# A change to a kernel

A Trainium2 kernel in Tile. Each change is traced through the code before it is run; then its result is given, and at the end why.

## The reference

~~~python
import jax, jax.numpy as jnp
from jax import lax
import numpy as np
D_MODEL = 1024
BATCH = 1
SEQ = 1024
DEPTH = 1
CHUNK = 64
MIX_WIDTH = D_MODEL
POOL_WIDTH = MIX_WIDTH // 2
POOL_WINDOWS = (2, 4, 8, 16)
POOL_GROUPS = len(POOL_WINDOWS)
POOL_GROUP_DIM = POOL_WIDTH // POOL_GROUPS
HGRN_WIDTH = MIX_WIDTH - POOL_WIDTH
HGRN_EXPAND = 128
HGRN_HEADS = HGRN_WIDTH // HGRN_EXPAND
HGRN_DK = HGRN_EXPAND
HGRN_DV = HGRN_WIDTH // HGRN_HEADS
IN_COLS = POOL_WIDTH + 4 * HGRN_WIDTH
D_FF = 2816
CONV_WIDTH = 3
LN_EPS = 1e-5
RMS_EPS = 1e-6
ALPHA = (2.0 * DEPTH) ** 0.25
BETA = (8.0 * DEPTH) ** -0.25
kernel_name = "hymba_pool_hgrn2_deepnorm_block"
def layer_norm(x, g, b):
    xf = x.astype(jnp.float32)
    mu = jnp.mean(xf, axis=-1, keepdims=True)
    var = jnp.mean(jnp.square(xf - mu), axis=-1, keepdims=True)
    y = (xf - mu) * lax.rsqrt(var + LN_EPS)
    return (y * g + b).astype(x.dtype)
def pool_mixer(xp, pool_w, pool_scale):
    B, T, _ = xp.shape
    xf = xp.astype(jnp.float32)
    cs0 = jnp.pad(jnp.cumsum(xf, axis=1), ((0, 0), (1, 0), (0, 0)))
    pos = jnp.arange(1, T + 1, dtype=jnp.float32)
    outs = []
    for gi, w in enumerate(POOL_WINDOWS):
        sl = slice(gi * POOL_GROUP_DIM, (gi + 1) * POOL_GROUP_DIM)
        c = cs0[..., sl]
        lagged = jnp.pad(c, ((0, 0), (w - 1, 0), (0, 0)))[:, :T]
        mean = (c[:, 1:] - lagged) / jnp.minimum(pos, float(w))[None, :, None]
        d = (mean - xf[..., sl]).astype(xp.dtype)
        outs.append(jnp.einsum('btc,cd->btd', d, pool_w[gi]))
    return jnp.concatenate(outs, axis=-1) * pool_scale
def hgrn2_mixer(q, f_pre, i, g, lb, gnorm_w):
    B, T, _ = q.shape
    nC = T // CHUNK
    H = HGRN_HEADS
    lbf = lb.astype(jnp.float32)
    forget = lbf + (1.0 - lbf) * jax.nn.sigmoid(f_pre.astype(jnp.float32))
    log_f = jnp.log(forget)
    k = 1.0 - forget
    qf = jax.nn.silu(q.astype(jnp.float32))
    def to_chunks(t, d):
        return t.astype(jnp.float32).reshape(B, nC, CHUNK, H, d).transpose(1, 0, 3, 2, 4)
    qh, lfh, kh = to_chunks(qf, HGRN_DK), to_chunks(log_f, HGRN_DK), to_chunks(k, HGRN_DK)
    vh = to_chunks(i, HGRN_DV)
    causal = jnp.tril(jnp.ones((CHUNK, CHUNK), dtype=bool))
    def step(S, inp):
        qc, lfc, kc, vc = inp
        b = jnp.cumsum(lfc, axis=2)
        diff = b[:, :, :, None, :] - b[:, :, None, :, :]
        decay = jnp.exp(jnp.where(causal[:, :, None], diff, -jnp.inf))
        scores = jnp.einsum('bhtd,bhsd,bhtsd->bhts', qc, kc, decay)
        o = jnp.einsum('bhts,bhse->bhte', scores, vc) \
            + jnp.einsum('bhtd,bhde->bhte', qc * jnp.exp(b), S)
        b_last = b[:, :, -1:, :]
        S = jnp.exp(b_last)[:, :, 0, :, None] * S \
            + jnp.einsum('bhsd,bhse->bhde', kc * jnp.exp(b_last - b), vc)
        return S, o
    S0 = jnp.zeros((B, H, HGRN_DK, HGRN_DV), jnp.float32)
    _, o = lax.scan(step, S0, (qh, lfh, kh, vh))
    o = o.transpose(1, 0, 3, 2, 4).reshape(B, T, H, HGRN_DV)
    o = o * lax.rsqrt(jnp.mean(jnp.square(o), axis=-1, keepdims=True) + RMS_EPS) * gnorm_w
    o = o * jax.nn.silu(g.astype(jnp.float32).reshape(B, T, H, HGRN_DV))
    return o.reshape(B, T, HGRN_WIDTH).astype(q.dtype)
def conv_gated_mlp(h, w_up, conv_w, conv_b, w_down):
    u = jnp.einsum('btd,df->btf', h, w_up)
    T = u.shape[1]
    up = jnp.pad(u, ((0, 0), (CONV_WIDTH - 1, 0), (0, 0)))
    uc = conv_b + sum(conv_w[j] * up[:, j:j + T] for j in range(CONV_WIDTH))
    a, v = jnp.split(uc, 2, axis=-1)
    return jnp.einsum('btf,fd->btd', jax.nn.gelu(a) * v, w_down)
def setup_inputs(seed: int = 0) -> dict:
    key = jax.random.key(seed)
    ks = jax.random.split(key, 16)
    n = jax.random.normal
    f32 = jnp.float32
    return {
        "x": n(ks[0], (BATCH, SEQ, D_MODEL), f32),
        "w_in": n(ks[1], (DEPTH, D_MODEL, IN_COLS), f32) * D_MODEL ** -0.5,
        "pool_w": n(ks[2], (DEPTH, POOL_GROUPS, POOL_GROUP_DIM, POOL_GROUP_DIM), f32) * POOL_GROUP_DIM ** -0.5,
        "pool_scale": 1.0 + 0.02 * n(ks[3], (DEPTH, POOL_WIDTH), f32),
        "hgrn_lb": n(ks[4], (DEPTH + 1, HGRN_WIDTH), f32),
        "hgrn_gnorm": 1.0 + 0.02 * n(ks[5], (DEPTH, HGRN_DV), f32),
        "w_out": n(ks[6], (DEPTH, MIX_WIDTH, D_MODEL), f32) * (MIX_WIDTH ** -0.5 * BETA),
        "ln1_g": 1.0 + 0.02 * n(ks[7], (DEPTH, D_MODEL), f32),
        "ln1_b": 0.02 * n(ks[8], (DEPTH, D_MODEL), f32),
        "w_up": n(ks[9], (DEPTH, D_MODEL, 2 * D_FF), f32) * D_MODEL ** -0.5,
        "conv_w": n(ks[10], (DEPTH, CONV_WIDTH, 2 * D_FF), f32) * CONV_WIDTH ** -0.5,
        "conv_b": 0.02 * n(ks[11], (DEPTH, 2 * D_FF), f32),
        "w_down": n(ks[12], (DEPTH, D_FF, D_MODEL), f32) * (D_FF ** -0.5 * BETA),
        "ln2_g": 1.0 + 0.02 * n(ks[13], (DEPTH, D_MODEL), f32),
        "ln2_b": 0.02 * n(ks[14], (DEPTH, D_MODEL), f32),
    }
def reference(x, w_in, pool_w, pool_scale, hgrn_lb, hgrn_gnorm, w_out, ln1_g, ln1_b,
              w_up, conv_w, conv_b, w_down, ln2_g, ln2_b):
    lb_all = jnp.cumsum(jax.nn.softmax(hgrn_lb.astype(jnp.float32), axis=0), axis=0)
    splits = [POOL_WIDTH, POOL_WIDTH + HGRN_WIDTH, POOL_WIDTH + 2 * HGRN_WIDTH,
              POOL_WIDTH + 3 * HGRN_WIDTH]
    h = x
    for l in range(DEPTH):
        proj = jnp.einsum('btd,dc->btc', h, w_in[l])
        xp, q, f_pre, i, g = jnp.split(proj, splits, axis=-1)
        y_a = pool_mixer(xp, pool_w[l], pool_scale[l])
        y_b = hgrn2_mixer(q, f_pre, i, g, lb_all[l], hgrn_gnorm[l])
        mix = jnp.einsum('btc,cd->btd', jnp.concatenate([y_a, y_b], axis=-1), w_out[l])
        h = layer_norm(ALPHA * h + mix, ln1_g[l], ln1_b[l])
        ffn = conv_gated_mlp(h, w_up[l], conv_w[l], conv_b[l], w_down[l])
        h = layer_norm(ALPHA * h + ffn, ln2_g[l], ln2_b[l])
    return h
_first_inputs = setup_inputs
def setup_inputs(seed=0):
    import zlib
    import numpy as np
    out = dict(_first_inputs(seed))
    spreads = {}
    factors = {'pool_scale': 8.0,
     'hgrn_lb': 2.865,
     'hgrn_gnorm': 8.0,
     'ln1_g': 2.728,
     'ln1_b': 2.846,
     'conv_b': 6.511,
     'ln2_g': 2.739,
     'ln2_b': 2.874}
    for name, (base, spread) in spreads.items():
        noise = np.random.default_rng([zlib.crc32(name.encode()), seed]).standard_normal(out[name].shape)
        drawn = base * np.exp(spread * noise) if base else spread * noise
        out[name] = __import__('jax').numpy.asarray(drawn.astype(out[name].dtype))
    for name, factor in factors.items():
        out[name] = (out[name] * factor).astype(out[name].dtype)
    return out
_narrow_inputs = setup_inputs
def setup_inputs(seed=0):
    out = dict(_narrow_inputs(seed))
    wider = {'pool_scale': 3.52, 'hgrn_gnorm': 4.19, 'ln2_g': 3.08, 'ln2_b': 3.08}
    for name, times in wider.items():
        mean = out[name].mean()
        out[name] = (mean + times * (out[name] - mean)).astype(out[name].dtype)
    return out
_drawn_inputs = setup_inputs
def setup_inputs(seed=0):
    import zlib
    import numpy as np
    out = dict(_drawn_inputs(seed))
    spreads = {}
    factors = {}
    for name, (base, spread) in spreads.items():
        noise = np.random.default_rng([zlib.crc32(name.encode()), seed]).standard_normal(out[name].shape)
        drawn = base * np.exp(spread * noise) if base else spread * noise
        out[name] = __import__('jax').numpy.asarray(drawn.astype(out[name].dtype))
    for name, factor in factors.items():
        out[name] = (out[name] * factor).astype(out[name].dtype)
    return out
~~~

## The kernel

This version passes the check below.

~~~python
from contextlib import ExitStack
import numpy as np
import concourse.bass as bass
import concourse.tile as tile
from concourse import mybir
from concourse._compat import with_exitstack
F32 = mybir.dt.float32
F32R = mybir.dt.float32r
U8 = mybir.dt.uint8
BF16 = mybir.dt.bfloat16
AF = mybir.ActivationFunctionType
ALU = mybir.AluOpType
AX = mybir.AxisListType
P = 128
T = 1024
D = 1024
KT = D // P
NH = 4
CW = 512
NC = T // P
NL = 7
DFF = 2816
NF = DFF // P
GRP = (2,) + (4,) * 5
ALPHA = 2.0 ** 0.25
LN_EPS = 1e-5
RMS_EPS = 1e-6
PK_LB, PK_PS, PK_CW, PK_CB, PK_IC = 0, 8, 12, 12 + 6 * NF, 12 + 8 * NF
PK_GN = PK_IC + 64
PK_LN = PK_GN + 1
PK_N = PK_LN + 2 * KT
SCRATCH = 1024
SPLIT = 5
SPREAD = (1, 3, 5, 6)
WARM = 16
GAPS = (8, 1.0, 4.5, 4, 7, 3.5, 9)
@with_exitstack
def block_kernel(ctx: ExitStack, tc: tile.TileContext, x, xT, w_ct, w_i, pool_w, w_out, w_up, w_down, pk, rows, masks, ident, out):
    nc = tc.nc
    V, A, G, PE = nc.vector, nc.scalar, nc.gpsimd, nc.tensor
    const = ctx.enter_context(tc.tile_pool(name="const", bufs=1))
    lnp = ctx.enter_context(tc.tile_pool(name="lnp", bufs=1))
    small = ctx.enter_context(tc.tile_pool(name="small", bufs=4))
    rawp = ctx.enter_context(tc.tile_pool(name="rawp", bufs=3))
    big = ctx.enter_context(tc.tile_pool(name="big", bufs=1))
    wp = ctx.enter_context(tc.tile_pool(name="wp", bufs=5))
    ps = ctx.enter_context(tc.tile_pool(name="ps", bufs=4, space=bass.MemoryType.PSUM))
    def unit():
        return ps.tile([P, 1024], F32, tag="u", name="u")
    def raw(src, pieces=1):
        r = rawp.tile([P, 1024], F32, tag="raw", name="raw")
        c = 1024 // pieces
        for i in range(pieces):
            nc.sync.dma_start(out=r[:, i * c:(i + 1) * c], in_=src[:, i * c:(i + 1) * c])
        return r
    def split(r, h, l):
        A.activation(out=h, in_=r, func=AF.Copy)
        V.tensor_tensor(out=l, in0=r, in1=h.bitcast(F32), op=ALU.subtract)
    def wpair():
        return wp.tile([P, 1024], F32R, tag="wh", name="wh"), wp.tile([P, 1024], F32R, tag="wl", name="wl")
    def weight(src, pieces=1):
        r = raw(src, pieces)
        h, l = wpair()
        c = 1024 // pieces
        for i in range(pieces):
            s = slice(i * c, (i + 1) * c)
            split(r[:, s], h[:, s], l[:, s])
        return h, l
    halves, whole = [slice(0, 512), slice(512, 1024)], slice(0, 1024)
    def mm3(o, ah, al, bh, bl, start, stop, **kw):
        PE.matmul(o, lhsT=ah, rhs=bh, start=start, stop=False, **kw)
        PE.matmul(o, lhsT=ah, rhs=bl, start=False, stop=False, **kw)
        PE.matmul(o, lhsT=al, rhs=bh, start=False, stop=stop, **kw)
    clock = [0.0]
    sides = []
    def tick(us):
        clock[0] += us
    def side(gen):
        sides.append([clock[0], gen])
    def pump(drain=False):
        while True:
            due = [s for s in sides if drain or s[0] <= clock[0]]
            if not due:
                return
            s = min(due, key=lambda e: e[0])
            try:
                s[0] = max(s[0], clock[0]) + next(s[1])
            except StopIteration:
                sides.remove(s)
    pkt = const.tile([P, PK_N], F32, name="pkt")
    identt = const.tile([P, P], F32, name="identt")
    onest = const.tile([P, P], F32R, name="onest")
    maskt = const.tile([P, NL, 512], U8, name="maskt")
    lbt = const.tile([P, 2, NH], F32, name="lbt")
    epst = const.tile([P, 2], F32, name="epst")
    bh = big.tile([P, KT, T], F32R, name="bh")
    bl = big.tile([P, KT, T], F32R, name="bl")
    hgp = tc.tile_pool(name="hgp", bufs=1)
    hg = hgp.__enter__()
    sets = [[hg.tile([P, 1024], F32, name=f"hg{i}_{j}") for j in range(5)] for i in range(2)]
    kmt = [lnp.tile([P, 1024], F32, tag=n, name=f"km{n}") for n in "gb"]
    yo = [hg.tile([P, 1024], F32, name=f"yo{j}") for j in range(NH)]
    vt = [hg.tile([P, 2, CW], F32, name=f"vt{j}") for j in range(4)]
    def proj_c(u, w, k, n):
        ns = slice(n * 512, (n + 1) * 512)
        ks = slice(k * P, (k + 1) * P)
        mm3(u[:, ns], w[0][:, ks], w[1][:, ks], bh[:, k, ns], bl[:, k, ns], k == 0, k == KT - 1)
    def proj_tile(w, k_outer=False):
        u = unit()
        kn = [(k, n) for k in range(KT) for n in range(2)] if k_outer else [(k, n) for n in range(2) for k in range(KT)]
        for k, n in kn:
            proj_c(u, w, k, n)
            tick(0.65)
            pump()
        return u
    def proj_i(ws):
        for tp in range(4):
            u = unit()
            for hf in range(2):
                ts = slice((2 * tp + hf) * P, (2 * tp + hf + 1) * P)
                o = u[:, hf * 512:(hf + 1) * 512]
                for k in range(KT):
                    ks = slice((k % 2) * 512, (k % 2 + 1) * 512)
                    wh, wl = ws[k // 2]
                    mm3(o, bh[:, k, ts], bl[:, k, ts], wh[:, ks], wl[:, ks], k == 0, k == KT - 1)
                    tick(0.65)
                    pump()
            A.activation(out=vt[tp], in_=u.rearrange("p (a b) -> p a b", a=2), func=AF.Copy)
            done.add(("v", tp))
    done = set()
    def col(c):
        return c // 2 * P + c % 2 * 512
    def vchunk(c, hs):
        j = c // 2 + c % 2 * 4
        return vt[j // 2][:, j % 2, hs]
    def view(t, off, *dims):
        return bass.AP(tensor=t.tensor, offset=off, ap=[[1024, P], *dims])
    def natural(ap, e):
        v = ap.rearrange("p (q e t) -> p q e t", e=2, t=P)[:, :, e, :]
        return v[:, :, ::-1] if e else v
    def stored(ap, e):
        return ap[:, e * 512:(e + 1) * 512].rearrange("p (q t) -> p q t", t=P)
    sumh, suml = (hg.tile([P, 1024], F32R, name=n) for n in ("sumh", "suml"))
    def sums_split(v):
        while "sum" in done:
            yield 0.5
        done.add("sum")
        split(v, sumh, suml)
    def sums():
        done.remove("sum")
        u = unit()
        for n in range(2):
            PE.matmul(u[:, halves[n]], lhsT=onest, rhs=sumh[:, halves[n]], start=True, stop=False)
            PE.matmul(u[:, halves[n]], lhsT=onest, rhs=suml[:, halves[n]], start=False, stop=True)
        tick(0.9)
        return u
    def hgrn_head(h, uf, uq):
        while h >= 2 and ("o", h - 2) not in done:
            yield 0.5
        F, K, Q, QF, sc = sets[h % 2]
        A.activation(out=F, in_=uf, func=AF.Sigmoid)
        V.tensor_scalar(out=F, in0=F, scalar1=lbt[:, 1, h:h + 1], scalar2=lbt[:, 0, h:h + 1], op0=ALU.mult, op1=ALU.add)
        V.tensor_scalar(out=K, in0=F, scalar1=-1.0, scalar2=1.0, op0=ALU.mult, op1=ALU.add)
        A.activation(out=Q, in_=uq, func=AF.Sigmoid)
        V.tensor_tensor(out=Q, in0=uq, in1=Q, op=ALU.mult)
        V.tensor_tensor(out=QF, in0=Q, in1=F, op=ALU.mult)
        V.tensor_tensor(out=Q, in0=Q, in1=K, op=ALU.mult)
        G.memset(sc, 0.0)
        yield GAPS[0] if h else GAPS[6]
        for lv in range(NL):
            hh = 1 << lv
            nb = 256 // hh
            def first(t, run=1, n=None):
                return view(t, 0, [512 + hh, 2], [2 * hh, nb], [run, n or hh])
            def second(t, run=1, n=None):
                return view(t, hh, [512 - hh, 2], [2 * hh, nb], [run, n or hh])
            km = kmt[h % 2][:, halves[lv % 2]]
            A.activation(out=km.rearrange("p (b o t) -> p o b t", o=2, t=hh), in_=first(K), func=AF.Copy)
            yield GAPS[1]
            ul = unit()
            for p in range(4):
                PE.matmul(ul[:, p * P:(p + 1) * P], lhsT=km[:, p * P:(p + 1) * P],
                          rhs=view(QF, p * P + hh, [2 * hh, 64 // hh], [512 - hh, 2], [1, hh]), start=True, stop=True)
            tick(0.9)
            if lv == 0:
                yield from sums_split(Q)
            if lv == 2:
                ud = sums()
                V.copy_predicated(out=sc.rearrange("p (o c) -> p o c", o=2),
                                  mask=maskt[:, 0:1, :].broadcast_to([P, 2, 512]),
                                  data=ud.rearrange("p (o c) -> p o c", o=2))
            V.tensor_tensor(out=first(K), in0=first(K), in1=second(F, 0), op=ALU.mult)
            V.tensor_tensor(out=second(QF), in0=second(QF), in1=first(F, 0), op=ALU.mult)
            o_t = "p (b o t) -> p o b t"
            V.copy_predicated(out=second(sc), mask=maskt[:, lv, :].rearrange(o_t, o=2, t=hh), data=ul[:, :512].rearrange(o_t, o=2, t=hh))
            V.tensor_tensor(out=view(F, 0, [512, 2], [2 * hh, nb]), in0=first(F, 1, 1).squeeze(3), in1=second(F, 1, 1).squeeze(3), op=ALU.mult)
            yield GAPS[2]
        while ("v", 3) not in done:
            yield 1.0
        hs = slice(h * P, (h + 1) * P)
        ut = unit()
        for c in range(NC - 1):
            PE.transpose(out=ut[:, c * P:(c + 1) * P], in_=K[:, col(c):col(c) + P], identity=identt)
        tick(1.0)
        KTr = Q
        A.activation(out=KTr[:, :7 * P], in_=ut[:, :7 * P], func=AF.Copy)
        yield GAPS[3]
        up = unit()
        for c in range(NC - 1):
            PE.matmul(up[:, c * P:(c + 1) * P], lhsT=KTr[:, c * P:(c + 1) * P], rhs=vchunk(c, hs), start=True, stop=True)
        tick(1.5)
        S = K
        V.tensor_copy(out=S[:, 0:P], in_=up[:, 0:P])
        for c in range(1, NC - 1):
            cs = slice(c * P, (c + 1) * P)
            V.scalar_tensor_tensor(out=S[:, cs], in0=S[:, (c - 1) * P:c * P], scalar=F[:, col(c):col(c) + 1], in1=up[:, cs], op0=ALU.mult, op1=ALU.add)
        yield GAPS[4]
        uo = unit()
        for c in range(NC):
            cs = slice(col(c), col(c) + P)
            PE.matmul(uo[:, cs], lhsT=vchunk(c, hs), rhs=sc[:, cs], start=True, stop=c == 0)
            if c:
                PE.matmul(uo[:, cs], lhsT=S[:, (c - 1) * P:c * P], rhs=QF[:, cs], start=False, stop=True)
        tick(3.3)
        sq = F
        A.activation(out=sq, in_=uo, func=AF.Square)
        yield from sums_split(sq)
        yield GAPS[5]
        us = sums()
        rs = Q
        A.activation(out=rs, in_=us, func=AF.Sqrt, scale=1.0 / P, bias=epst[:, 1:2])
        for i in range(4):
            c = slice(i * 256, (i + 1) * 256)
            V.reciprocal(out=rs[:, c], in_=rs[:, c])
            yield 2.0
        V.scalar_tensor_tensor(out=yo[h], in0=uo, scalar=pkt[:, PK_GN:PK_GN + 1], in1=rs, op0=ALU.mult, op1=ALU.mult)
        done.add(("o", h))
    def gate(h, u, sg):
        while h == 2 and ("p", 0) not in done:
            yield 0.5
        A.activation(out=sg, in_=u, func=AF.Sigmoid)
        V.tensor_tensor(out=sg, in0=u, in1=sg, op=ALU.mult)
        while ("o", h) not in done:
            yield 0.5
        V.tensor_tensor(out=yo[h], in0=yo[h], in1=sg, op=ALU.mult)
        done.add(("g", h))
    def pool_group(g, u, bufs, y, need):
        b0, b1, b2 = bufs
        while need not in done or (("p", g + 1) if g < 3 else ("g", 0)) not in done:
            yield 0.5
        for e in range(2):
            A.activation(out=natural(b0, e), in_=stored(u, e), func=AF.Copy)
        cur = b0
        yield 1.0
        for i in range(g + 1):
            w = 1 << i
            nxt = b1 if i % 2 == 0 else b2
            V.tensor_tensor(out=nxt[:, w:], in0=cur[:, w:], in1=cur[:, :T - w], op=ALU.add)
            G.tensor_copy(out=nxt[:, :w], in_=cur[:, :w])
            cur = nxt
            yield 1.3
        w = 2 << g
        G.tensor_tensor(out=cur[:, :16], in0=cur[:, :16], in1=pkt[:, PK_IC + 16 * g:PK_IC + 16 * (g + 1)], op=ALU.mult)
        G.tensor_tensor(out=cur[:, :16], in0=cur[:, :16], in1=b0[:, :16], op=ALU.subtract)
        V.scalar_tensor_tensor(out=cur[:, 16:], in0=cur[:, 16:], scalar=1.0 / w, in1=b0[:, 16:], op0=ALU.mult, op1=ALU.subtract)
        yield 1.3
        dh, dl = wpair()
        split(cur, dh, dl)
        yield 3.0
        gs = slice(g * P, (g + 1) * P)
        u2 = unit()
        for n in range(2):
            ns = slice(n * 512, (n + 1) * 512)
            mm3(u2[:, ns], pwh[:, gs], pwl[:, gs], dh[:, ns], dl[:, ns], True, True)
        tick(1.3)
        A.activation(out=y, in_=u2, func=AF.Identity, scale=pkt[:, PK_PS + g:PK_PS + g + 1])
        done.add(("p", g))
    warm = const.tile([P, 256], BF16, name="warm")
    V.memset(warm, 0.0)
    uw = unit()
    for i in range(WARM):
        PE.matmul(uw[:, :256], lhsT=warm[:, :P], rhs=warm, start=True, stop=True)
    stage = sets[0] + sets[1][2:]
    first, rest = slice(0, P), slice(P, 1024)
    ws = [wpair() for j in range(3)]
    def load(src, r, h, l, c, q=nc.sync):
        q.dma_start(out=r[:, c], in_=src[:, c])
        split(r[:, c], h[:, c], l[:, c])
    def load_w(j, c, q=nc.sync):
        load(w_ct[j], stage[j], *ws[j], c, q)
    def load_x(k, c):
        load(xT[k], stage[3 + k % 5], bh[:, k, :], bl[:, k, :], c)
    load_w(0, first, nc.scalar)
    load_x(0, halves[0])
    load_x(0, halves[1])
    load_w(1, first)
    load_w(2, first)
    load_w(0, rest)
    load_x(1, whole)
    load_w(1, rest)
    load_w(2, rest)
    us = [unit() for j in range(3)]
    for k in range(KT):
        if k >= 2:
            load_x(k, whole)
        if k == KT - 2:
            nc.sync.dma_start(out=pkt, in_=pk)
        if k == KT - 1:
            wq1 = weight(w_ct[3])
        for u, w in zip(us, ws):
            for n in range(2):
                proj_c(u, w, k, n)
    u0, u1, u2 = us
    mraw = sets[1][0][:, :NL * P]
    nc.sync.dma_start(out=mraw, in_=masks)
    nc.sync.dma_start(out=identt, in_=ident)
    for lv in range(NL):
        G.tensor_copy(out=maskt[:, lv, :].rearrange("p (c t) -> p c t", t=P),
                      in_=mraw[:, lv * P:(lv + 1) * P].rearrange("p (o t) -> p o t", o=1).broadcast_to([P, 4, P]))
    ones = sets[1][1][:, :P]
    G.memset(ones, 1.0)
    A.activation(out=onest, in_=ones, func=AF.Copy)
    V.memset(epst[:, 0:1], -0.5)
    V.memset(epst[:, 1:2], RMS_EPS)
    l3 = pkt[:, PK_LB:PK_LB + 8].rearrange("p (r h) -> p r h", r=2)
    mx = small.tile([P, NH], F32, tag="mx", name="mx", bufs=1)
    ex = small.tile([P, 2, NH], F32, tag="ex", name="ex", bufs=1)
    V.tensor_tensor(out=mx, in0=l3[:, 0, :], in1=l3[:, 1, :], op=ALU.max)
    for r in range(2):
        V.tensor_tensor(out=ex[:, r, :], in0=l3[:, r, :], in1=mx, op=ALU.subtract)
    A.activation(out=ex, in_=ex, func=AF.Exp)
    V.tensor_tensor(out=mx, in0=ex[:, 0, :], in1=ex[:, 1, :], op=ALU.add)
    V.reciprocal(out=mx, in_=mx)
    V.tensor_tensor(out=lbt[:, 0, :], in0=ex[:, 0, :], in1=mx, op=ALU.mult)
    V.tensor_scalar(out=lbt[:, 1, :], in0=lbt[:, 0, :], scalar1=-1.0, scalar2=1.0, op0=ALU.mult, op1=ALU.add)
    side(hgrn_head(0, u0, u1))
    wi = [weight(w_i[j]) for j in range(4)]
    pump()
    uq1 = proj_tile(wq1)
    uf1 = u2
    side(hgrn_head(1, uf1, uq1))
    proj_i(wi)
    pwh, pwl = (hg.tile([P, 512], F32R, name=n) for n in ("pwh", "pwl"))
    rp = rawp.tile([P, 1024], F32, tag="raw", name="rawpw")
    nc.sync.dma_start(out=rp[:, :512], in_=pool_w)
    split(rp[:, :512], pwh, pwl)
    ya = [sets[0][3], sets[0][4], sets[1][3], sets[1][4]]
    tmp = [hg.tile([P, 1024], F32, name=f"tmp{j}") for j in range(2)]
    pb = [tmp[0], sets[0][1], sets[0][2]]
    need = [("o", 2), ("o", 2), ("o", 3), ("o", 3)]
    uf = None
    ahead = [weight(w_ct[4])]
    for j in range(4, 16):
        while len(ahead) < 3 and j + len(ahead) < 16:
            ahead.append(weight(w_ct[j + len(ahead)]))
        w = ahead.pop(0)
        u = proj_tile(w, k_outer=j == 15)
        if j < 8:
            if j % 2 == 0:
                uf = u
            else:
                side(hgrn_head(j // 2, uf, u))
        elif 10 <= j < 14:
            side(pool_group(13 - j, u, pb, ya[j - 10], need[j - 10]))
        else:
            h = j - 8 if j < 10 else j - 12
            side(gate(h, u, tmp[h % 2]))
    pump(drain=True)
    for i, g in enumerate((3, 2, 1, 0)):
        split(ya[i], bh[:, g, :], bl[:, g, :])
    for h in range(NH):
        for e in range(2):
            split(stored(yo[h], e), natural(bh[:, 4 + h, :], e), natural(bl[:, 4 + h, :], e))
    hgp.__exit__(None, None, None)
    zd, hd = [[tc.dram_tile([P, D], F32, name=f"{n}{t}") for t in range(NC)] for n in ("zd", "hd")]
    gd = [tc.dram_tile([P, T], F32, name=f"gd{f}") for f in range(NF)]
    tpp = tc.tile_pool(name="tpp", bufs=1, reuse_waits="tile")
    tp = tpp.__enter__()
    th, tlo = (tp.tile([P, 3, 4, 512], F32R, name=n) for n in ("th", "tlo"))
    zpp = tc.tile_pool(name="zpp", bufs=3, reuse_waits="tile")
    zp = zpp.__enter__()
    z = {}
    def row(i, tag):
        r = lnp.tile([P, D], F32, tag=tag, name=f"row{i}")
        nc.sync.dma_start(out=r, in_=rows[i:i + 1, :].broadcast_to([P, D]))
        return r
    def rstd(mv):
        rs = small.tile([P, 1], F32, tag="rs", name="rs")
        G.tensor_scalar(out=rs, in0=mv[:, 1:2], scalar1=LN_EPS, scalar2=None, op0=ALU.add)
        G.tensor_tensor(out=rs, in0=rs, in1=epst[:, 0:1], op=ALU.pow)
        return rs
    late_shift = []
    def layer_norm(zt, gam, bet, st6, how, sink=None, last=False):
        mv = small.tile([P, 2], F32, tag="mv", name="mv")
        V.bn_aggr(out=mv, in_=st6.rearrange("p a b -> p (a b)"))
        rs = rstd(mv)
        while late_shift:
            late_shift.pop()()
        if how == "spread":
            V.scalar_tensor_tensor(out=zt, in0=zt, scalar=mv[:, 0:1], in1=gam, op0=ALU.subtract, op1=ALU.mult)
            A.activation(out=zt, in_=zt, func=AF.Identity, scale=rs)
            def shift(c):
                G.tensor_tensor(out=zt[:, c], in0=zt[:, c], in1=bet[:, c], op=ALU.add)
                nc.sync.dma_start(out=sink[:, c], in_=zt[:, c])
            if last:
                shift(halves[0])
                late_shift.append(lambda: shift(halves[1]))
            else:
                shift(whole)
            return
        parts = halves if how == "halves" else [slice(0, D)]
        for c in parts:
            V.scalar_tensor_tensor(out=zt[:, c], in0=zt[:, c], scalar=mv[:, 0:1], in1=gam[:, c], op0=ALU.subtract, op1=ALU.mult)
        if how == "halves":
            parts = [halves[0], slice(512, 768), slice(768, 1024)]
        for c in parts:
            V.scalar_tensor_tensor(out=zt[:, c], in0=zt[:, c], scalar=rs, in1=bet[:, c], op0=ALU.mult, op1=ALU.add)
            if sink is not None:
                nc.sync.dma_start(out=sink[:, c], in_=zt[:, c])
    def stats(zt, c, st6):
        V.bn_stats(out=st6[:, c.start // 512, :], in_=zt[:, c])
    w_rows = [None] * KT
    wop = tc.tile_pool(name="wop", bufs=1, side="right", reuse_waits="tile")
    wo_pool = wop.__enter__()
    def out_weight(k):
        if k < 5:
            return weight(w_out[k])
        r = raw(w_out[k])
        h, l = (wo_pool.tile([P, 1024], F32R, name=f"wo{n}{k}") for n in "hl")
        split(r, h, l)
        return h, l
    def out_proj(us, tl, seq=None, at=None):
        for i, (k, ns_) in enumerate(seq or [(k, (0, 1)) for k in range(KT)]):
            if at is not None and i == at[0]:
                at[1]()
            if w_rows[k] is None:
                w_rows[k] = out_weight(k)
            wh, wl = w_rows[k]
            for u, t in zip(us, tl):
                ts = slice(t * P, (t + 1) * P)
                for n in ns_:
                    ns = slice(n * 512, (n + 1) * 512)
                    mm3(u[:, ns], bh[:, k, ts], bl[:, k, ts], wh[:, ns], wl[:, ns], k == 0, k == KT - 1)
    first_half = {}
    def scaled(o, u):
        for k in range(KT):
            ks = slice(k * P, (k + 1) * P)
            A.activation(out=o[:, ks], in_=u[:, ks], func=AF.Identity, scale=pkt[:, PK_LN + k:PK_LN + k + 1],
                         bias=pkt[:, PK_LN + KT + k:PK_LN + KT + k + 1])
    def blocks(ap):
        return ap.rearrange("p (k t) -> p k t", t=P)
    def hidden(t):
        ut = unit()
        for k in range(KT):
            PE.transpose(out=ut[:, k * P:(k + 1) * P], in_=z[t][:, k * P:(k + 1) * P], identity=identt)
        ts = slice(t * P, (t + 1) * P)
        if t < 4:
            r = first_half[t] = zp.tile([P, 1024], F32, tag="fh", name="fh", bufs=2)
            scaled(r, ut)
            split(blocks(r), bh[:, :, ts], bl[:, :, ts])
            return
        r = first_half.pop(t - 4)
        q = lnp.tile([P, 1024], F32, tag="g", name="hq")
        d = lnp.tile([P, 1024], F32, tag="b", name="hd")
        scaled(q, ut)
        lo, hi = halves
        s = slice(ts.start - 512, ts.stop - 512)
        V.tensor_tensor(out=d[:, lo], in0=r[:, lo], in1=q[:, lo], op=ALU.subtract)
        V.scalar_tensor_tensor(out=d[:, hi], in0=q[:, hi], scalar=-1.0, in1=d[:, lo], op0=ALU.mult, op1=ALU.subtract)
        split(blocks(d[:, hi]), th[:, 0, :, s], tlo[:, 0, :, s])
        split(blocks(d[:, lo]), bh[:, 0:4, ts], bl[:, 0:4, ts])
        V.tensor_tensor(out=r[:, lo], in0=q[:, hi], in1=q[:, lo], op=ALU.subtract)
        split(blocks(r[:, lo]), th[:, 1, :, s], tlo[:, 1, :, s])
        V.tensor_tensor(out=r[:, hi], in0=r[:, hi], in1=d[:, hi], op=ALU.add)
        split(blocks(r[:, hi]), th[:, 2, :, s], tlo[:, 2, :, s])
        split(blocks(q[:, hi]), bh[:, 4:8, ts], bl[:, 4:8, ts])
    def z_load(t):
        z[t] = zp.tile([P, D], F32, tag="z", name="z")
        nc.sync.dma_start(out=z[t], in_=x[t])
    def norm1(u, t, parts=(slice(0, 1024),)):
        st6 = small.tile([P, 2, 6], F32, tag="st6", name="st6")
        for p in parts:
            V.scalar_tensor_tensor(out=z[t][:, p], in0=z[t][:, p], scalar=ALPHA, in1=u[:, p], op0=ALU.mult, op1=ALU.add)
            for c in halves:
                if p.start <= c.start < p.stop:
                    stats(z[t], c, st6)
        mv = small.tile([P, 2], F32, tag="mv", name="mv")
        V.bn_aggr(out=mv, in_=st6.rearrange("p a b -> p (a b)"))
        V.tensor_scalar(out=z[t], in0=z[t], scalar1=mv[:, 0:1], scalar2=rstd(mv), op0=ALU.subtract, op1=ALU.mult)
        nc.sync.dma_start(out=zd[t], in_=z[t])
    raws = {}
    def raw_up(i):
        if i not in raws:
            raws[i] = raw(w_up[i])
        return raws[i]
    late = []
    for tl in ((0, 4, 1), (5,), (2,), (3,), (6,)):
        us = [unit() for t in tl]
        for t in tl:
            z_load(t)
        out_proj(us, tl)
        while len(late) > 1:
            hidden(late.pop(0))
        late += tl
        if tl == (6,):
            z_load(7)
            for i in (0, NF, 1):
                raw_up(i)
        for u, t in zip(us, tl):
            norm1(u, t)
    hidden(late.pop(0))
    u7 = unit()
    early, rest = range(5), range(5, KT)
    seq = [(k, (n,)) for ks in (early, rest) for n in range(2) for k in ks]
    out_proj([u7], (7,), seq, (10, lambda: hidden(late.pop(0))))
    wop.__exit__(None, None, None)
    uap = tc.tile_pool(name="uap", bufs=2, side="right", reuse_waits="tile")
    ua = uap.__enter__()
    ops, outs = {}, {}
    lo, hi = halves
    def parts(w):
        return [[e[:, c] for e in w] for c in halves]
    def prep(f):
        ra, rv = raw_up(f), raw_up(NF + f)
        w = wpair()
        split(ra, *w)
        o = ops[f] = {}
        o["11"], o["12"] = parts(w)
        yield
        s1 = ua.tile([P, 512], F32, tag="s1", name="s1")
        V.tensor_tensor(out=s1, in0=rv[:, lo], in1=rv[:, hi], op=ALU.add)
        V.tensor_tensor(out=rv[:, lo], in0=ra[:, lo], in1=rv[:, lo], op=ALU.add)
        yield
        V.tensor_tensor(out=ra[:, lo], in0=s1, in1=ra[:, lo], op=ALU.add)
        V.tensor_tensor(out=ra[:, hi], in0=ra[:, lo], in1=ra[:, hi], op=ALU.add)
        yield
        w = wpair()
        split(ra, *w)
        o["s2"], o["s4"] = parts(w)
        yield
        w = wpair()
        split(rv, *w)
        o["s3"], o["22"] = parts(w)
        yield
        o["s1"] = [ua.tile([P, 512], F32R, tag=f"w1{n}", name=f"w1{n}", bufs=1) for n in "hl"]
        split(s1, *o["s1"])
    def prod(o, w, b, start, stop):
        for k in range(4):
            ks = slice(k * P, (k + 1) * P)
            mm3(o, w[0][:, ks], w[1][:, ks], b[0][:, k, :], b[1][:, k, :], start and k == 0, stop and k == 3, skip_group_check=True)
    def block(k, n):
        return [e[:, k * 4:(k + 1) * 4, halves[n]] for e in (bh, bl)]
    B11, T1, B21, B22 = block(0, 0), block(0, 1), block(1, 0), block(1, 1)
    T2, T3, T4 = [[e[:, i] for e in (th, tlo)] for i in range(3)]
    def pair(f):
        w = ops[f]
        a, v = outs[f] = [ua.tile([P, T], F32, tag=f"u{n}", name=f"u{n}") for n in "av"]
        u = unit()
        c1, c2 = u[:, lo], u[:, hi]
        prod(c1, w["11"], B11, True, False)
        A.activation(out=a[:, lo], in_=c1, func=AF.Copy)
        yield
        prod(c2, w["12"], B21, True, True)
        V.tensor_tensor(out=a[:, lo], in0=c2, in1=a[:, lo], op=ALU.add)
        yield
        prod(c1, w["s2"], T2, False, False)
        A.activation(out=a[:, hi], in_=c1, func=AF.Copy)
        yield
        u = unit()
        c3, c4 = u[:, lo], u[:, hi]
        prod(c3, w["s1"], T1, True, False)
        yield
        prod(c1, w["s3"], T3, False, True)
        A.activation(out=v[:, lo], in_=c1, func=AF.Copy)
        V.scalar_tensor_tensor(out=v[:, hi], in0=c3, scalar=-1.0, in1=v[:, lo], op0=ALU.mult, op1=ALU.subtract)
        yield
        prod(c4, w["22"], T4, True, True)
        V.tensor_tensor(out=v[:, lo], in0=c4, in1=v[:, lo], op=ALU.subtract)
        yield
        prod(c3, w["s4"], B22, False, True)
        V.tensor_tensor(out=a[:, hi], in0=c3, in1=a[:, hi], op=ALU.add)
    def conv(c, u, ft):
        cw = PK_CW + 3 * ft
        A.activation(out=c, in_=u, func=AF.Identity, scale=pkt[:, cw + 2:cw + 3], bias=pkt[:, PK_CB + ft:PK_CB + ft + 1])
        for j in (1, 0):
            V.scalar_tensor_tensor(out=c[:, 2 - j:], in0=u[:, :T - 2 + j], scalar=pkt[:, cw + j:cw + j + 1], in1=c[:, 2 - j:], op0=ALU.mult, op1=ALU.add)
    def post(f):
        a, v = outs.pop(f)
        cv, ca = (ug.tile([P, T], F32, tag=f"c{n}", name=f"c{n}") for n in "va")
        conv(cv, v, NF + f)
        yield
        yield
        conv(ca, a, f)
        yield
        A.activation(out=ca, in_=ca, func=AF.Gelu_apprx_tanh)
        yield
        V.tensor_tensor(out=ca, in0=ca, in1=cv, op=ALU.mult)
        nc.sync.dma_start(out=gd[f], in_=ca)
    def step(gens, n=1):
        for i in range(n):
            for g in gens:
                next(g, None)
    preps = [prep(f) for f in range(NF)]
    step([preps[0]])
    step([preps[1]])
    step([preps[0]], 2)
    norm1(u7, 7, halves)
    step([preps[0]], 3)
    pairs = [pair(0), pair(1)]
    step(pairs[:1], 2)
    hidden(7)
    step(pairs[1:], 2)
    zpp.__exit__(None, None, None)
    ugp = tc.tile_pool(name="ugp", bufs=2, reuse_waits="tile")
    ug = ugp.__enter__()
    norm_rows = [row(0, "g"), row(1, "b")]
    def residual():
        for t in range(NC):
            zr = ug.tile([P, D], F32, tag="zr", name="zr", bufs=1)
            G.dma_start(out=zr, in_=zd[t])
            for r, op in zip(norm_rows, (ALU.mult, ALU.add)):
                G.tensor_tensor(out=zr, in0=zr, in1=r, op=op)
                yield
            G.dma_start(out=hd[t], in_=zr)
    res = residual()
    step([pairs[0], preps[1]], 6)
    step([pairs[1], post(0), preps[2]], 6)
    for f in range(2, NF - 1):
        step([res])
        step([pair(f), post(f - 1), preps[f + 1]], 7)
    step([res])
    g2, b2 = row(2, "g"), row(3, "b")
    groups, f0 = [], 0
    for n in GRP:
        groups.append(list(range(f0, f0 + n)))
        f0 += n
    wd = [None] * NF
    def down_weight(f):
        if f % 10 < 5:
            wd[f] = weight(w_down[f])
            return
        r = raw(w_down[f])
        wd[f] = [dn.tile([P, 1024], F32R, tag=f"d{n}", name=f"d{n}") for n in "hl"]
        split(r, *wd[f])
    def gated(f):
        r = raw(gd[f])
        split(r, bh[:, f % 8, :], bl[:, f % 8, :])
    def first_group():
        for f in groups[0]:
            down_weight(f)
            yield
        for i in range(3):
            yield
        for f in groups[0]:
            gated(f)
            yield
    step([pair(NF - 1), first_group()], 7)
    for p in (post(NF - 2), post(NF - 1)):
        step([p], 6)
    ugp.__exit__(None, None, None)
    tpp.__exit__(None, None, None)
    uap.__exit__(None, None, None)
    zq = ctx.enter_context(tc.tile_pool(name="zq", bufs=1, reuse_waits="tile"))
    dn = ctx.enter_context(tc.tile_pool(name="dn", bufs=5, side="right", reuse_waits="tile"))
    z = [zq.tile([P, D], F32, name=f"z{t}") for t in range(NC)]
    for t in range(NC):
        nc.sync.dma_start(out=z[t], in_=hd[t])
    for gi, fs in enumerate(groups):
        last = gi == len(groups) - 1
        ahead = [] if last else list(groups[gi + 1])
        for t in range(NC):
            ts = slice(t * P, (t + 1) * P)
            st6 = small.tile([P, 2, 6], F32, tag="st6", name="st6") if last else None
            us = [unit(), unit()] if last and t >= SPLIT else [unit()] * 2
            def drain(u, c):
                V.tensor_tensor(out=z[t][:, c], in0=u[:, c], in1=z[t][:, c], op=ALU.add)
                stats(z[t], c, st6)
            for u, c in zip(us, halves):
                for f in fs:
                    mm3(u[:, c], bh[:, f % 8, ts], bl[:, f % 8, ts], wd[f][0][:, c], wd[f][1][:, c], f == fs[0], f == fs[-1])
                if last and t >= SPLIT:
                    drain(u, c)
            if not last:
                if gi == 0:
                    V.scalar_tensor_tensor(out=z[t], in0=z[t], scalar=ALPHA, in1=u, op0=ALU.mult, op1=ALU.add)
                else:
                    V.tensor_tensor(out=z[t], in0=u, in1=z[t], op=ALU.add)
                if ahead:
                    f = ahead.pop(0)
                    down_weight(f)
                    gated(f)
                continue
            if t < SPLIT:
                for c in halves:
                    drain(u, c)
            layer_norm(z[t], g2, b2, st6, "spread" if t in SPREAD else "whole" if t < NC - 1 else "halves", out[t * P:(t + 1) * P, :], t == NC - 2)
def _consts():
    s = np.arange(P)
    t = np.arange(P)
    masks = np.concatenate([s[:, None] // (1 << lv) == t[None, :] // (1 << lv) for lv in range(NL)], axis=1).astype(np.float32)
    ic = np.zeros((4, 16), np.float32)
    for g in range(4):
        ic[g] = 1.0 / np.minimum(np.arange(1, 17), 2 << g)
    return np.ascontiguousarray(masks), np.eye(P, dtype=np.float32), np.tile(ic.reshape(1, 64), (P, 1)).astype(np.float32)
def kernel(**inputs):
    import concourse.bacc as _bacc
    import concourse.tile as _tile
    from concourse import mybir as _mybir
    from concourse.bass_utils import run_bass_kernel_spmd as _run
    a = {k: np.asarray(v) for k, v in inputs.items()}
    x = a["x"][0]
    w_in = a["w_in"][0]
    def tiles(w):
        n = w.shape[1] // P
        return w.reshape(KT, P, n, P).transpose(2, 1, 0, 3).reshape(n, P, KT * P)
    wt = tiles(w_in)
    q0, f0 = 4, 8
    order = [f0, q0, f0 + 1, q0 + 1, f0 + 2, q0 + 2, f0 + 3, q0 + 3, 16, 17, 3, 2, 1, 0, 18, 19]
    w_i = w_in[:, 1536:1536 + CW].reshape(4, 2, P, CW).transpose(0, 2, 1, 3).reshape(4, P, 1024)
    chunks = np.arange(T).reshape(NC, P)
    order_t = np.concatenate([chunks[0::2].ravel(), chunks[1::2, ::-1].ravel()])
    masks, ident, ic = _consts()
    lb = a["hgrn_lb"].reshape(2, NH, P).transpose(2, 0, 1).reshape(P, 8)
    psc = a["pool_scale"][0].reshape(4, P).T
    cw = a["conv_w"][0].reshape(3, 2 * NF, P).transpose(2, 1, 0).reshape(P, 6 * NF)
    cb = a["conv_b"][0].reshape(2 * NF, P).T
    ins = {
        "x": x.reshape(NC, P, D),
        "xT": x.T[:, order_t].reshape(KT, P, T),
        "w_ct": wt[order],
        "w_i": w_i,
        "pool_w": a["pool_w"][0].transpose(1, 0, 2).reshape(P, 512),
        "w_out": a["w_out"][0].reshape(KT, P, D),
        "w_up": tiles(a["w_up"][0]),
        "w_down": a["w_down"][0].reshape(NF, P, D),
        "pk": np.concatenate([lb, psc, cw, cb, ic, a["hgrn_gnorm"][0].reshape(P, 1),
                              a["ln1_g"][0].reshape(KT, P).T, a["ln1_b"][0].reshape(KT, P).T], axis=1),
        "rows": np.concatenate([a["ln1_g"], a["ln1_b"], a["ln2_g"], a["ln2_b"]], axis=0),
        "masks": masks,
        "ident": ident,
    }
    nc = _bacc.Bacc("TRN2", target_bir_lowering=False, num_devices=1, dynamic_dma_scratch_size=SCRATCH)
    arrays, args = {}, []
    for name, v in ins.items():
        v = np.ascontiguousarray(v)
        arrays[f"in_{name}"] = v
        args.append(nc.dram_tensor(f"in_{name}", v.shape, _mybir.dt.from_np(v.dtype), kind="ExternalInput").ap())
    args.append(nc.dram_tensor("out_0", (T, D), F32, kind="ExternalOutput").ap())
    with _tile.TileContext(nc) as tc:
        block_kernel(tc, *args)
    r = _run(nc, [arrays], core_ids=[0])
    return r.results[0]["out_0"].reshape(1, T, D)
~~~

## The check

Each version is built for the chip and then run in the instruction-level simulator with its race detector on. The run must end, and the outputs must be finite and agree with the reference within bounds. A version can fail by a data race, a semaphore race, a deadlock, NaN or inf, wrong values, a read of memory that it has not written, or a refusal by the build. The simulator fills memory that was never written with NaN and refuses most reads of bytes that still belong to an earlier tile. Tile gives a tile its slot at its first write; tiles of one tag take their slots in the order in which the code first writes them, while other ready work may be reordered; a deadlock over slots is found when the kernel is built.

## Change 1, to the kernel above

~~~diff
--- before.py
+++ after.py
@@ -33,6 +33,7 @@
 SPLIT = 5
 SPREAD = (1, 3, 5, 6)
 WARM = 16
+BRIDGE = 2
 GAPS = (8, 1.0, 4.5, 4, 7, 3.5, 9)
 @with_exitstack
 def block_kernel(ctx: ExitStack, tc: tile.TileContext, x, xT, w_ct, w_i, pool_w, w_out, w_up, w_down, pk, rows, masks, ident, out):
@@ -372,7 +373,7 @@
         for e in range(2):
             split(stored(yo[h], e), natural(bh[:, 4 + h, :], e), natural(bl[:, 4 + h, :], e))
     hgp.__exit__(None, None, None)
-    zd, hd = [[tc.dram_tile([P, D], F32, name=f"{n}{t}") for t in range(NC)] for n in ("zd", "hd")]
+    zd = [tc.dram_tile([P, D], F32, name=f"zd{t}") for t in range(NC)]
     gd = [tc.dram_tile([P, T], F32, name=f"gd{f}") for f in range(NF)]
     tpp = tc.tile_pool(name="tpp", bufs=1, reuse_waits="tile")
     tp = tpp.__enter__()
@@ -506,9 +507,13 @@
             z_load(7)
             for i in (0, NF, 1):
                 raw_up(i)
+            for i in (NF + 1, 2):
+                raws[i] = zp.tile([P, D], F32, tag="z", name="z")
         for u, t in zip(us, tl):
             norm1(u, t)
     hidden(late.pop(0))
+    for i in (NF + 1, 2):
+        nc.sync.dma_start(out=raws[i], in_=w_up[i])
     u7 = unit()
     early, rest = range(5), range(5, KT)
     seq = [(k, (n,)) for ks in (early, rest) for n in range(2) for k in ks]
@@ -554,13 +559,18 @@
     T2, T3, T4 = [[e[:, i] for e in (th, tlo)] for i in range(3)]
     def pair(f):
         w = ops[f]
-        a, v = outs[f] = [ua.tile([P, T], F32, tag=f"u{n}", name=f"u{n}") for n in "av"]
         u = unit()
         c1, c2 = u[:, lo], u[:, hi]
         prod(c1, w["11"], B11, True, False)
+        if f == BRIDGE:
+            yield
+            prod(c2, w["12"], B21, True, True)
+            yield
+        a, v = outs[f] = [ua.tile([P, T], F32, tag=f"u{n}", name=f"u{n}") for n in "av"]
         A.activation(out=a[:, lo], in_=c1, func=AF.Copy)
-        yield
-        prod(c2, w["12"], B21, True, True)
+        if f != BRIDGE:
+            yield
+            prod(c2, w["12"], B21, True, True)
         V.tensor_tensor(out=a[:, lo], in0=c2, in1=a[:, lo], op=ALU.add)
         yield
         prod(c1, w["s2"], T2, False, False)
@@ -601,35 +611,27 @@
             for g in gens:
                 next(g, None)
     preps = [prep(f) for f in range(NF)]
-    step([preps[0]])
-    step([preps[1]])
-    step([preps[0]], 2)
+    step(preps[:2])
     norm1(u7, 7, halves)
-    step([preps[0]], 3)
-    pairs = [pair(0), pair(1)]
+    step(preps[2:3])
+    step(preps[:1], 2)
+    pairs = [pair(f) for f in range(3)]
     step(pairs[:1], 2)
+    step(pairs[1:2])
     hidden(7)
-    step(pairs[1:], 2)
+    step(preps[:1], 3)
+    step(pairs[1:2])
+    step(pairs[2:], 2)
+    step([pairs[0], preps[1]], 6)
+    step(preps[2:3])
     zpp.__exit__(None, None, None)
     ugp = tc.tile_pool(name="ugp", bufs=2, reuse_waits="tile")
     ug = ugp.__enter__()
-    norm_rows = [row(0, "g"), row(1, "b")]
-    def residual():
-        for t in range(NC):
-            zr = ug.tile([P, D], F32, tag="zr", name="zr", bufs=1)
-            G.dma_start(out=zr, in_=zd[t])
-            for r, op in zip(norm_rows, (ALU.mult, ALU.add)):
-                G.tensor_tensor(out=zr, in0=zr, in1=r, op=op)
-                yield
-            G.dma_start(out=hd[t], in_=zr)
-    res = residual()
-    step([pairs[0], preps[1]], 6)
-    step([pairs[1], post(0), preps[2]], 6)
+    step([pairs[1], post(0), preps[2]], 4)
+    step(pairs[2:])
+    step([pairs[1], preps[2]], 3)
     for f in range(2, NF - 1):
-        step([res])
-        step([pair(f), post(f - 1), preps[f + 1]], 7)
-    step([res])
-    g2, b2 = row(2, "g"), row(3, "b")
+        step([pairs[2] if f == 2 else pair(f), post(f - 1), preps[f + 1]], 7)
     groups, f0 = [], 0
     for n in GRP:
         groups.append(list(range(f0, f0 + n)))
@@ -663,8 +665,14 @@
     zq = ctx.enter_context(tc.tile_pool(name="zq", bufs=1, reuse_waits="tile"))
     dn = ctx.enter_context(tc.tile_pool(name="dn", bufs=5, side="right", reuse_waits="tile"))
     z = [zq.tile([P, D], F32, name=f"z{t}") for t in range(NC)]
-    for t in range(NC):
-        nc.sync.dma_start(out=z[t], in_=hd[t])
+    g1, b1_ = row(0, "g"), row(1, "b")
+    left = list(range(NC))
+    def residual():
+        t = left.pop(0)
+        zn = zq.tile([P, D], F32, tag="zn", name="zn", bufs=2)
+        nc.sync.dma_start(out=zn, in_=zd[t])
+        V.scalar_tensor_tensor(out=zn, in0=zn, scalar=ALPHA, in1=g1, op0=ALU.mult, op1=ALU.mult)
+        V.tensor_tensor(out=z[t], in0=z[t], in1=zn, op=ALU.add)
     for gi, fs in enumerate(groups):
         last = gi == len(groups) - 1
         ahead = [] if last else list(groups[gi + 1])
@@ -682,13 +690,17 @@
                     drain(u, c)
             if not last:
                 if gi == 0:
-                    V.scalar_tensor_tensor(out=z[t], in0=z[t], scalar=ALPHA, in1=u, op0=ALU.mult, op1=ALU.add)
+                    V.scalar_tensor_tensor(out=z[t], in0=b1_, scalar=ALPHA, in1=u, op0=ALU.mult, op1=ALU.add)
                 else:
                     V.tensor_tensor(out=z[t], in0=u, in1=z[t], op=ALU.add)
                 if ahead:
                     f = ahead.pop(0)
                     down_weight(f)
                     gated(f)
+                elif left and gi:
+                    residual()
+                    if not left:
+                        g2, b2 = row(2, "g"), row(3, "b")
                 continue
             if t < SPLIT:
                 for c in halves:
~~~

### Trace

**Step 1. The hunks in order.**
- `BRIDGE = 2` is a new constant, read in `pair`.
- The `hd` DRAM tiles go; `zd` (8 tiles) stays.
- `raws[NF + 1]` and `raws[2]` become tiles of `zp`, tag `z` (3 slots). Their DMAs come after a `hidden(...)` call.
- `pair(2)` delays its `ua` tiles `a, v` past the first two products.
- The start of the `prep`/`pair`/`post` schedule is rewritten, and the GpSimd `residual` goes. `zpp` closes at another point.
- At the end, `g1, b1_` are rows in `lnp`, and `zn` is a new tag of `zq` with 2 slots.
- The `gi == 0` drain uses `b1_`. A new `residual()` runs in later groups, and `g2, b2` load when `left` is empty.

**Step 2. The tiles of tag `z`.** Can the two weight loads get slots? The write order is z0, z4, z1, z5, z2, z3, z6, z7, then raw NF+1, then raw 2.
- `late` gives hidden(0) and hidden(4) in trip (5,), hidden(1) in (2,), hidden(5) in (3,), hidden(2) in (6,), and hidden(3) after the loop.
- With z6 and z7 live, raw NF+1 takes the slot that z3 frees.
- Raw 2 needs z6's slot, and hidden(6) comes later in the code, inside `out_proj([u7], ...)`.
- hidden(6) reads z6, an `fh` tile, `lnp` tiles and PSUM, and nothing in that path needs raw 2. Its store `zd[6]` is already written in `norm1`. No cycle forms.

**Step 3. `wp` and `rawp` slots.** After the early part of `u7`, the five `wh` slots of `w_rows` 0..4 are free, since `seq` finishes k 0..4 for both n in its first ten entries.
- The new order is #1 prep0, #2 prep1, #3 prep2, #4 and #5 prep0 steps 4 and 5. #6 and #7 (prep1) then take the slots of #1 and #2.
- #1 is last read by pair0's first two advances and #2 by pair1's first two; both come earlier in the code.
- #8 (prep2 step 4) can take the slot of #3, read by pair2's first two advances, which the bridge places early.
- `raw_up(NF + 2)` needs raw 0's slot, freed at prep0 step 4. That step needs #4, whose first write comes after #3's, and no later DMA. This closes too.

**Step 4. PSUM units.** Four slots exist. u7, pair0, pair1 and the `ut` of hidden(7) fill them. pair2 takes u7's slot after `norm1(u7, 7, halves)`, and pair0's second unit takes that of `ut`. pair1's second unit follows pair0's end. No hold is circular.

**Step 5. `zpp` closing.** Before `zpp.__exit__`, prep2 has advanced twice, once at `step(preps[2:3])` and once just before the exit. Its steps 3 and 4 still use `ra`, which is `raws[2]` in `zp`: `V.tensor_tensor(out=ra[:, lo], in0=s1, in1=ra[:, lo], op=ALU.add)` and `split(ra, *w)`. `ug` opens over that space, and `cv` of `post(0)` is written first in code order. If a tile's release follows all its accessors, a tile of `ug` on the bytes of `ra` waits for `ra`. Whether the builder accepts a tile after its pool has closed is not shown, so this place stays open.

**Step 6. Do the generators run to their ends?** `step` advances each generator n times.
- `prep` has 5 yields and needs 6 advances. prep0 gets 1+2+3 = 6, prep1 gets 1+6, prep2 gets 1+1+4+3.
- `pair` has 6 yields and needs 7. pair0 gets 2+6, pair1 gets 1+1+4+3 = 9, pair2 gets 2+1+7.
- `post` has four yields: after `conv(cv, v, NF + f)`, a bare one, after `conv(ca, a, f)`, and after the Gelu. It needs 5.

`post(0)` appears only in `step([pairs[1], post(0), preps[2]], 4)`. Advance 1 does the `cv` conv, advance 2 nothing, advance 3 the `ca` conv, advance 4 `A.activation(out=ca, ..., func=AF.Gelu_apprx_tanh)`. It then rests at its fourth yield.

**Step 7. Is `post(0)` resumed anywhere?** The generator is built inside that list, so no name keeps it. The following `step([pairs[1], preps[2]], 3)` leaves it out, and the loop starts at f = 2 with `post(f - 1)`, that is `post(1)`, for 7 advances. The trip f = 10 runs `post(9)`, and the last trip f = 20 runs `post(19)`. `post(20)` and `post(21)` follow with 6 each. So the fifth advance of `post(0)` never happens, and neither `V.tensor_tensor(out=ca, in0=ca, in1=cv, op=ALU.mult)` nor `nc.sync.dma_start(out=gd[f], in_=ca)` is emitted for f = 0. Before the change it had 6 advances.

**Step 8. Who reads `gd[0]`?** `GRP` starts with 2, so `groups[0]` is [0, 1]. `first_group` calls `gated(0)`, which runs `r = raw(gd[f])`: a DMA reads the DRAM tile `gd0`. No instruction anywhere writes `gd0`, so the read takes memory never written on every schedule. If it went through, the NaN fill would reach `bh[:, 0, :]`, the first group's products and every row of the output.

**Step 9. The end of the kernel.**
- `gi == 0` gives ALPHA·b1 + u, and each `residual()` adds ALPHA·g1·zn, which sums to ALPHA·h + u.
- At gi = 1, t = 0..3 consume `ahead`, and t = 4..7 handle rows 0..3. gi = 2 handles rows 4..7, and at t = 7 `g2, b2` load.
- gi = 0 is skipped by `elif left and gi`, so `z[t]` is always written before the addition.
- `b1_` is last read in gi = 0 and `g1` in the final `residual()`, so reuse of their single slots is ordered. Operands are SBUF fp32 with at most one PSUM input, within the rule the Trainium skill's PSUM page gives for VectorE.

**Step 10. Space at the end.** The resident pools come to about 130 KiB, z to 32, zn to 8 and `dn` to 40, about 210 KiB. The pair phase comes to about 130 + 48 + 16 + 24 = 218 KiB, and it loses the 4 KiB of `zr`. Growth does not exceed the earlier peak.

**Step 11. Weighing.** The certain fault is the dropped fifth advance of `post(0)`: `gd[0]` is read and never written. The use of `raws[2]` after `zpp` closes is a second, uncertain one, and a refusal by the build would come from it. The forecast is a failure by a read of never-written memory, with NaN as its consequence if the read were let through.

Verdict before the run: it reads memory that it has not written, or goes out of bounds (chance of passing: 3 in 100).

### Result

The version produced NaN or inf.

~~~text
NonfiniteError: gd0_1992 has 131072 nan elements, 100%
~~~

## Trying a fix

Steps 6 to 8 already found this: `post(0)` gets four advances and is dropped, so its product and its store into `gd[0]` are never emitted. The message's `gd0_1992` is that DRAM tile, and 131072 = 128 × 1024 elements, 100%, is all of it.

~~~diff
--- before.py
+++ after.py
@@ -628,7 +628,8 @@
     ugp = tc.tile_pool(name="ugp", bufs=2, reuse_waits="tile")
     ug = ugp.__enter__()
-    step([pairs[1], post(0), preps[2]], 4)
+    post0 = post(0)
+    step([pairs[1], post0, preps[2]], 4)
     step(pairs[2:])
-    step([pairs[1], preps[2]], 3)
+    step([pairs[1], post0, preps[2]], 3)
     for f in range(2, NF - 1):
         step([pairs[2] if f == 2 else pair(f), post(f - 1), preps[f + 1]], 7)
~~~

A named generator gets 4 + 3 = 7 advances where 5 suffice, so `gd[0]` is stored before `gated(0)` reads it. The patch adds no tile, weight pair or PSUM unit; the slots of `ca` and `cv` are released after the product and store. The build already accepted `raws[2]` used after its pool closes. What remains is a race or wrong values in the later part, where the residual sum recounts correctly. Chance of passing: 88 in 100.

The patched version passed the check.

The run confirms that the missing advance was the fault, and that the rest of change 1 passes the build and simulator; the patched version was not run on a chip. The patch cures the fault, since `gd[0]` is now stored. It gives up no part of the change and adds no wait of its own. A single `step([post0])` before the loop at f = 2 would do as well.

## Why change 1 failed

The rule comes from the code: a generator emits only the sections that it is advanced through, and the one after its last yield needs an advance more than it has yields. In the first kernel `post(0)` had 6 advances in `step([pairs[1], post(0), preps[2]], 6)`, one to spare. The code settles the chip as well: `gated(0)` would load whatever DRAM held, and the products of block 0 would be wrong. Not run there.

The trace in hindsight. Steps 6 to 8 decided it. Step 11 forecast a refused read, with NaN only "if the read were let through"; the message reports the NaN in `gd0` itself.

Step 6 is false for `pair(2)` in "`pair` has 6 yields and needs 7": the bridge branch has 7 yields and needs 8 advances. It gets 2+1+7 = 10, so no harm follows.

Step 5 left open whether `raws[2]` may be used after `zpp` closes, resting on builder behaviour not printed. The patched version keeps that use and passes, so the doubt is settled for the build and simulator.

To carry over. When a schedule that advances generators by counted steps is rewritten, count each generator's yields against all its advances, and check that an unfinished one is still held somewhere, by a name or in a list, and is resumed. Whatever stands after the last yield, a store to DRAM or anything else, needs one advance more than the number of yields on the path that the generator takes.
